# A change to a kernel

A Trainium2 kernel in raw Bass. Each change is traced through the code before it is run; then its result is given, and at the end why.

## The inputs

From the reference program:

~~~python
D_MODEL = 1024
BATCH = 1
SEQ = 1024
DEPTH = 2
DEC_BATCH = 8
DEC_SEQ = 8
PAST_LEN = 8192
PAGE_SIZE = 128
N_MIXERS = 2
N_ATT_LAYERS = (DEPTH + 1) // 2
N_DN_LAYERS = DEPTH // 2
EPS = 1e-6
N_HEADS = 8
HEAD_DIM = D_MODEL // N_HEADS
N_KV_HEADS = 2
GROUP = N_HEADS // N_KV_HEADS
ATT_WIDTH = N_HEADS * HEAD_DIM
IDX_HEADS = 8
IDX_DIM = 64
TOPK_MAX = 256
Q_BLOCK = 128
ATT_SIZES = (ATT_WIDTH, N_KV_HEADS * HEAD_DIM, N_KV_HEADS * HEAD_DIM, IDX_HEADS * IDX_DIM, IDX_DIM, IDX_HEADS, ATT_WIDTH)
ATT_IN = 2 * ATT_WIDTH + 2 * N_KV_HEADS * HEAD_DIM + IDX_HEADS * IDX_DIM + IDX_DIM + IDX_HEADS
DN_HEADS = 8
DN_DK = 128
DN_DV = 128
DN_WIDTH = DN_HEADS * DN_DV
CONV_W = 4
CONV_DIM = 2 * DN_HEADS * DN_DK + DN_WIDTH
CHUNK = 64
DN_IN = CONV_DIM + DN_WIDTH + 2 * DN_HEADS
kernel_name = 'dsa_gated_deltanet_hybrid_step'
_drawn_inputs = setup_inputs
def setup_inputs(seed: int = 0) -> dict:
    key = jax.random.key(seed)
    ks = jax.random.split(key, 24)
    n_pages = PAST_LEN // PAGE_SIZE
    n_pool = (5 * DEC_BATCH * n_pages) // 4
    def nrm(k, shape, scale=1.0):
        return scale * jax.random.normal(k, shape, jnp.float32)
    page_table = jax.random.permutation(ks[7], n_pool)[: DEC_BATCH * n_pages].reshape(DEC_BATCH, n_pages).astype(jnp.int32)
    dt = jnp.exp(jax.random.uniform(ks[20], (N_DN_LAYERS, DN_HEADS), jnp.float32, np.log(1e-3), np.log(1e-1)))
    return {
        'x_prompt': nrm(ks[0], (BATCH, SEQ, D_MODEL)),
        'x_sample': nrm(ks[1], (DEC_BATCH, DEC_SEQ, D_MODEL)),
        'cache_k': nrm(ks[2], (n_pool, PAGE_SIZE, N_ATT_LAYERS, N_KV_HEADS, HEAD_DIM)),
        'cache_v': nrm(ks[3], (n_pool, PAGE_SIZE, N_ATT_LAYERS, N_KV_HEADS, HEAD_DIM)),
        'cache_idx_k': nrm(ks[4], (n_pool, PAGE_SIZE, N_ATT_LAYERS, IDX_DIM)),
        'state_dn_S': nrm(ks[5], (DEC_BATCH, N_DN_LAYERS, DN_HEADS, DN_DK, DN_DV), 0.1),
        'state_dn_conv': nrm(ks[6], (DEC_BATCH, N_DN_LAYERS, CONV_W - 1, CONV_DIM)),
        'page_table': page_table,
        'att_norm': 1.0 + nrm(ks[8], (N_ATT_LAYERS, D_MODEL), 0.05),
        'att_w_in': nrm(ks[9], (N_ATT_LAYERS, D_MODEL, ATT_IN), D_MODEL ** -0.5),
        'att_q_gain': 1.0 + nrm(ks[10], (N_ATT_LAYERS, HEAD_DIM), 0.05),
        'att_k_gain': 1.0 + nrm(ks[11], (N_ATT_LAYERS, HEAD_DIM), 0.05),
        'att_ik_gain': 1.0 + nrm(ks[12], (N_ATT_LAYERS, IDX_DIM), 0.05),
        'att_w_out': nrm(ks[13], (N_ATT_LAYERS, ATT_WIDTH, D_MODEL), ATT_WIDTH ** -0.5),
        'dn_norm': 1.0 + nrm(ks[14], (N_DN_LAYERS, D_MODEL), 0.05),
        'dn_w_in': nrm(ks[15], (N_DN_LAYERS, D_MODEL, DN_IN), D_MODEL ** -0.5),
        'dn_conv_w': nrm(ks[16], (N_DN_LAYERS, CONV_W, CONV_DIM), CONV_W ** -0.5),
        'dn_A_log': jnp.log(jax.random.uniform(ks[17], (N_DN_LAYERS, DN_HEADS), jnp.float32, 1.0, 16.0)),
        'dn_dt_bias': dt + jnp.log(-jnp.expm1(-dt)),
        'dn_o_gain': 1.0 + nrm(ks[18], (N_DN_LAYERS, DN_DV), 0.05),
        'dn_w_out': nrm(ks[19], (N_DN_LAYERS, DN_WIDTH, D_MODEL), DN_WIDTH ** -0.5),
    }
def setup_inputs(seed=0):
    import zlib
    import numpy as np
    out = dict(_drawn_inputs(seed))
    spreads = {}
    factors = {'att_q_gain': 8.0}
    for name, (base, spread) in spreads.items():
        noise = np.random.default_rng([zlib.crc32(name.encode()), seed]).standard_normal(out[name].shape)
        drawn = base * np.exp(spread * noise) if base else spread * noise
        out[name] = __import__('jax').numpy.asarray(drawn.astype(out[name].dtype))
    for name, factor in factors.items():
        out[name] = (out[name] * factor).astype(out[name].dtype)
    return out
~~~

## The kernel

This version passes the check below. Parts that the changes do not touch are left out, as marked.

~~~python
from contextlib import ExitStack
import numpy as np
import concourse.bass as bass
from concourse import mybir
F32 = mybir.dt.float32
I32 = mybir.dt.int32
U32 = mybir.dt.uint32
ALU = mybir.AluOpType
ACT = mybir.ActivationFunctionType
AX = mybir.AxisListType
P = 128
DM = 1024
KT = DM // P
SEQ = 1024
NT = SEQ // P + 1
ROWS = NT * P
DB, DS = 8, 8
NS = DB * DS
# ... lines 19 to 22 left out
H, G, HD = 8, 2, 128
GRP = H // G
IH, ID = 8, 64
TOPK = 256
EPS = 1e-6
NB = SEQ // P
FREE = TOPK // P
# ... lines 30 to 32 left out
BIG = 1e30
Q0, K0, V0 = 0, 1024, 1280
IQ0, IK0, IW0, G0 = 1536, 2048, 2112, 2120
# ... lines 36 to 44 stand in the diff
NGI = PAST // (KEYS * P)
RING = 8
def cols(n):
    return slice(0, NS) if n == 0 else slice(NS + (n - 1) * P, NS + n * P)
def rows(n):
    return slice(0, NS if n == 0 else P)
# ... lines 51 to 60 left out
    def link(ins):
        n[0] += 1
        ins.then_inc(sem, 1)
        eng.wait_ge(sem, n[0])
    return link
def parts_of(i):
    w = (i + 1) * P
    cw = w if w <= 512 else w // 2
    return [(h, a, cw) for h in range(IH) for a in range(0, w, cw)]
def prompt_topk(keep, junk, dve, link):
    def block(i):
        return keep["key_mask"][:, KM[i]:KM[i + 1]]
    cnt, rej, cand, room = (keep[k] for k in ("bs_cnt", "bs_rej", "bs_cand", "bs_room"))
    def count(pair, op, thr):
        a = 0
        for s, i in enumerate(pair):
            w = (i + 1) * P
            ins = dve.tensor_scalar(junk[:, a:a + w], block(i), thr(s), 0.0, op, ALU.add, accum_out=cnt[:, s:s + 1])
            a += w
        link(ins)
    def value(s):
        return cand[:, s:s + 1].bitcast(F32)
    def bit(pair, k):
        if k == 0:
            count(pair, ALU.is_ge, lambda s: 0.0)
            link(dve.tensor_scalar(rej[:], cnt[:], float(TOPK), -1.0, ALU.is_lt, ALU.mult))
            link(dve.tensor_scalar(cand[:], rej[:], 1 << 30, None, ALU.bitwise_xor))
        else:
            b = 31 - k
            count(pair, ALU.is_ge, value)
            link(dve.tensor_scalar(rej[:], cnt[:], float(TOPK), float(1 << b), ALU.is_lt, ALU.mult))
            nxt = 1 << (b - 1) if b else 0
            link(dve.scalar_tensor_tensor(cand[:], cand[:], nxt, rej[:], ALU.bitwise_xor, ALU.bitwise_xor))
    def choose(pair, s):
        if s == 0:
            count(pair, ALU.is_gt, value)
            link(dve.tensor_scalar(room[:], cnt[:], -1.0, float(TOPK), ALU.mult, ALU.add))
        v, w = block(pair[s]), (pair[s] + 1) * P
        same, upto = junk[:, 0:w], junk[:, w:2 * w]
        link(dve.tensor_scalar(same, v, value(s), None, ALU.is_equal))
        link(dve.tensor_tensor_scan(upto, same, same, 0.0, ALU.add, ALU.bypass))
        link(dve.scalar_tensor_tensor(same, upto, room[:, s:s + 1], same, ALU.is_le, ALU.mult))
        link(dve.scalar_tensor_tensor(v, v, value(s), same, ALU.is_gt, ALU.add))
        link(dve.tensor_scalar(v, v, -1.0, BIG, ALU.add, ALU.mult))
    def run(first, last):
        for n in range(first, min(last, len(PAIRS) * UNITS)):
            pair, k = PAIRS[n // UNITS], n % UNITS
            if k < 32:
                bit(pair, k)
            else:
                choose(pair, k - 32)
    return run
def index_project(nc, env):
    d, keep = env["dram"], env["keep"]
    NTRIO = NT // 3
    XR = 3
    NEW = DS // 2
    with ExitStack() as ctx:
        def sb(name, shape, dt=F32):
            return ctx.enter_context(nc.sbuf_tensor(name, shape, dt))
        def sem(name):
            return new_sem(nc, env, "ix_" + name)
        wq = sb("w_iq", [P, KT, IH * ID])
        wk = sb("w_ik", [P, KT, ID + IH])
        gx = sb("gx", [P, DM])
        gik = sb("gik", [P, ID])
        x = sb("x", [P, XR, DM])
# ... lines 128 to 133 stand in the diff
        topj = sb("junk_topk", [P, 2 * 4 * P])
        causal = sb("causal_p", [P, P])
        ssx = sb("ssx", [P, 2, 1])
# ... lines 137 to 149 left out
        tpb = ctx.enter_context(nc.psum_tensor("tp_x", [P, 2, 4, P], F32))
        ikp = ctx.enter_context(nc.psum_tensor("ik_ps", [P, 2, 512], F32))
        iqp = ctx.enter_context(nc.psum_tensor("iq_ps", [P, 2, 512], F32))
        ksp = ctx.enter_context(nc.psum_tensor("key_score", [P, 2, 512], F32))
# ... lines 154 to 160 stand in the diff
        zeroed, ptf_ok, ptb_ok, idx_ok, prep_ok = (sem(s) for s in ("zeroed", "ptf_ok", "ptb_ok", "idx_ok", "prep_ok"))
        pool_chain, dch, iwl_in = sem("pool_chain"), sem("dve_chain"), sem("iwl_in")
        ik_out = [env["stores"]["ik_out0"], env["stores"]["ik_out1"]]
# ... lines 164 to 170 left out
        parts = [(i,) + q for i in range(FREE, NB) for q in parts_of(i)]
        first_part = {i: min(k for k, q in enumerate(parts) if q[0] == i) for i in range(FREE, NB)}
        first_part[NB] = len(parts)
# ... lines 174 to 176 left out
        def _(sp):
            def load(n):
                sp.dma_start(x[:, n % XR, :], d["x_all"][n * P:(n + 1) * P, :]).then_inc(x_in[n % XR], 16)
            def store(n):
                sp.wait_ge(ikk_ok, n + 1)
                sp.dma_start(d["ik_all"][n * P:n * P + rows(n).stop, :], ikk[rows(n), n % 2, 0, :]).then_inc(ik_out[n % 2], 16)
            wv = d["att_w_in"].rearrange("l (k p) n -> p (l k) n", p=P)
            load(0)
            sp.dma_start(ident[:], d["c_ident"]).then_inc(const_in, 16)
# ... lines 186 to 192 stand in the diff
            with nc.allow_non_contiguous_dma(reason="512 page ids"):
                sp.dma_start(pti[:], d["page_table"].rearrange("b (g k) -> k (b g)", k=16)).then_inc(pt_in, 16)
            sp.dma_start(e16[:], d["c_e16"]).then_inc(pt_in, 16)
            sp.dma_start(j8[:], d["c_j8"]).then_inc(pt_in, 16)
            sp.dma_start(delta16[:], d["c_delta16"]).then_inc(pt_in, 16)
            for n in range(NT):
                if n + XR < NT:
                    sp.wait_ge(tp_done, use["T", n] + 2)
# ... lines 201 to 212 left out
            sp.wait_ge(ik_out[0], 16 * ((NT + 1) // 2))
            sp.wait_ge(ik_out[1], 16 * (NT // 2))
        @block.gpsimd
# ... lines 216 to 221 stand in the diff
                if n >= 2:
                    pool.wait_ge(xn_ok, n - 1)
                link(pool.tensor_scalar(msx[:, par, :], ssx[:, par, :], 1.0 / DM, EPS, ALU.mult, ALU.add))
                pool.tensor_tensor(rsx[:, par, :], msx[:, par, :], mhalf[:], ALU.pow).then_inc(rsx_ok, 1)
            def rms_ik(n):
                par = n % 2
                pool.wait_ge(ssi_ok, n + 1)
                if n >= 2:
                    pool.wait_ge(ikk_ok, n - 1)
                link(pool.tensor_scalar(msi[rows(n), par, :], ssi[rows(n), par, :], 1.0 / ID, EPS, ALU.mult, ALU.add))
                pool.tensor_tensor(rsi[rows(n), par, :], msi[rows(n), par, :], mhalf[rows(n), :], ALU.pow).then_inc(rsi_ok, 1)
            for n in range(3):
                rms_x(n)
            pool.memset(bd[:], 0.0)
            pool.memset(wred[:], 0.0).then_inc(zeroed, 1)
            for r in range(NTRIO):
                for n in range(3 * r, 3 * r + 3):
                    if n + 3 < NT:
                        rms_x(n + 3)
# ... lines 241 to 244 left out
        def _(pe):
            def transposes_x(n):
                b = use["T", n]
                pe.wait_ge(xn_ok, n + 1)
                for u in range(2):
                    if b + u >= 2:
                        pe.wait_ge(tp_evac, b + u - 1)
                    for j in range(4):
                        k = 4 * u + j
                        ins = pe.transpose(tpb[:, (b + u) % 2, j, :], x[:, n % XR, k * P:(k + 1) * P], ident[:])
                    ins.then_inc(tp_done, 1)
            def keys(n):
                pe.wait_ge(tp_evac, use["T", n] + 2)
                if n == 0:
                    pe.wait_ge(wk_in, 16)
                if n >= 2:
                    pe.wait_ge(ik_taken, n - 1)
                for k in range(KT):
                    ins = pe.matmul(ikp[rows(n), n % 2, 0:ID + IH], xnT[:, k, cols(n)], wk[:, k, :], start=(k == 0), stop=(k == KT - 1))
                ins.then_inc(ik_done, 1)
            def transpose_ik(n):
                b = use["I", n]
                pe.wait_ge(ikk_ok, n + 1)
                if b >= 2:
                    pe.wait_ge(tp_evac, b - 1)
                m = NS if n == 0 else P
                pe.transpose(tpb[:, b % 2, 0, 0:m], ikk[rows(n), n % 2, :, :].rearrange("p a e -> p (a e)"), ident[0:m, 0:m]).then_inc(tp_done, 1)
            def queries(r):
                a, e = cols(3 * r).start, cols(3 * r + 2).stop
                if r == 0:
                    pe.wait_ge(wq_in, 16)
# ... lines 276 to 280 left out
                        ins = pe.matmul(iqp[:, q % 2, 0:e - a], wq[:, k, g * P:(g + 1) * P], xnT[:, k, a:e], start=(k == 0), stop=(k == KT - 1))
                    ins.then_inc(iq_done, 1)
            def key_scores(i):
# ... lines 284 to 295 stand in the diff
                    if n % 3:
                        keys(n - 1)
                keys(3 * r + 2)
# ... lines 299 to 301 left out
                if r == 0:
                    pe.wait_ge(ptf_ok, 1)
                    pe.matmul(ksp[:, 0, 0:DB * NGI], e16[:], ptf[:], start=True, stop=True).then_inc(ptb_ok, 1)
                    pe.wait_ge(idx_ok, 1)
# ... lines 306 to 311 stand in the diff
        def _(act):
            def square_x(n):
# ... lines 314 to 319 left out
                act.activation(junk[:], x[:, n % XR, :], ACT.Square, accum_out=ssx[:, par, :]).then_inc(ssx_ok, 1)
            def evac_x(n):
                b = use["T", n]
                m = NS if n == 0 else P
                for u in range(2):
                    act.wait_ge(tp_done, b + u + 1)
                    act.copy(xnT[:, 4 * u:4 * u + 4, cols(n)], tpb[:, (b + u) % 2, :, 0:m]).then_inc(tp_evac, 1)
            def take_keys(n):
# ... lines 328 to 330 left out
                act.mul(iw_nat[rows(n), n, :], ikp[rows(n), n % 2, ID:ID + IH], IH ** -0.5 * ID ** -0.5)
                act.copy(ikr[rows(n), n % 2, :], ikp[rows(n), n % 2, 0:ID]).then_inc(ik_taken, 1)
# ... lines 333 to 337 left out
                act.activation(junk_i[rows(n), :], ikr[rows(n), n % 2, :], ACT.Square, accum_out=ssi[rows(n), n % 2, :]).then_inc(ssi_ok, 1)
            def evac_ik(n):
# ... lines 340 to 346 stand in the diff
                    q = 4 * r + g
                    act.wait_ge(iq_done, q + 1)
                    act.copy(iqT[:, g, a:e], iqp[:, q % 2, 0:e - a]).then_inc(iq_ok, 1)
            def relus(i):
                for k in range(first_part[i], first_part[i + 1]):
                    cw = parts[k][3]
# ... lines 353 to 355 left out
                    act.activation(rl[:, k % 2, 0:cw], ksp[:, k % 2, 0:cw], ACT.Relu).then_inc(relu_ok, 1)
# ... lines 357 to 373 left out
        def _(dve):
            link = chain(dve, dch)
            toplink = env["topk_chain"]["link"] = chain(dve, env["topk_chain"]["sem"])
            topk = prompt_topk(keep, topj, dve, toplink)
# ... lines 378 to 380 left out
            def norm_ik(n):
                dve.wait_ge(rsi_ok, n + 1)
                if n >= 2:
                    dve.wait_ge(ik_out[n % 2], 16 * (n // 2))
                    dve.wait_ge(tp_done, use["I", n - 2] + 1)
                for a in range(2):
                    ins = dve.scalar_tensor_tensor(ikk[rows(n), n % 2, a, :], ikr[rows(n), n % 2, :], rsi[rows(n), n % 2, :], gik[rows(n), :], ALU.mult, ALU.mult)
                ins.then_inc(ikk_ok, 1)
            def add_parts(i):
                for k in range(first_part[i], first_part[i + 1]):
                    _, h, a, cw = parts[k]
                    s = key_mask[:, KM[i] + a:KM[i] + a + cw]
                    wh = iw_nat[:, i + 1, h:h + 1]
                    dve.wait_ge(relu_ok, k + 1)
                    if h == 0:
                        dve.tensor_scalar(s, rl[:, k % 2, 0:cw], wh, None, ALU.mult).then_inc(added, 1)
                    else:
                        dve.wait_ge(added, k - len(range(0, (i + 1) * P, cw)) + 1)
                        dve.scalar_tensor_tensor(s, rl[:, k % 2, 0:cw], wh, s, ALU.mult, ALU.add).then_inc(added, 1)
# ... lines 400 to 408 stand in the diff
            for i in range(FREE):
                if i > 0:
                    dve.memset(key_mask[:, KM[i]:KM[i] + i * P], 0.0)
                dve.tensor_copy(key_mask[:, KM[i] + i * P:KM[i + 1]], causal[:])
            for r in range(NTRIO):
# ... lines 414 to 417 left out
                if r == 0:
                    dve.wait_ge(ptb_ok, 1)
                    link(dve.tensor_scalar(idxf[:], ksp[:, 0, 0:DB * NGI], float(RPG), j8[:], ALU.mult, ALU.add))
                    dve.tensor_copy(idx[:].rearrange("p a b -> p (a b)"), idxf[:]).then_inc(idx_ok, 1)
                    dve.wait_ge(zeroed, 1)
                    dve.wait_ge(iq_ok, 4)
                    dve.wait_ge(tp_evac, use["I", 0] + 1)
                    for u in range(2):
                        for hp in range(2):
                            dst = bd[u * 64:(u + 1) * 64, :, u * 64:(u + 1) * 64].rearrange("k b (hh two t) -> k b hh two t", two=2, t=DS)[:, :, :, hp, :]
# ... lines 428 to 434 stand in the diff
                            a, q = 64 * u + DS * b, slice(64 * u, 64 * (u + 1))
# ... lines 436 to 441 stand in the diff
                        topk(*TOPK_IN["index"])
            dve.wait_ge(prep_ok, 1)
def gather_keys(pool, d, keep, k_in, first, last):
    rows = d["cache_idx_k"].rearrange("n (j r) l e -> (n j) (r l e)", r=KEYS)
    for n in range(first, last):
        pool.indirect_dma_start(
            keep["kraw"][:, n % RING, :, :].rearrange("p r e -> p (r e)"), None, rows,
            bass.IndirectOffsetOnAxis(ap=keep["idx_page"][:, n % DB, n // DB:n // DB + 1], axis=0),
        ).then_inc(k_in[n % RING], 16)
def sample_scores(nc, env):
    d, keep = env["dram"], env["keep"]
    HALF = PAST // 2
    NEW = DS // 2
    CW = 512
    with ExitStack() as ctx:
        def sb(name, shape, dt=F32):
            return ctx.enter_context(nc.sbuf_tensor(name, shape, dt))
        def sem(name):
            return new_sem(nc, env, name)
        cmn = sb("new_causal", [P, NEW])
        kTs = sb("kTs", [P, 2, CW])
        rl = sb("relu_s", [P, 2, CW])
        junk = sb("junk_topk_s", [P, 2 * 8 * P])
# ... lines 465 to 468 left out
        ident, scores, bd, wred, ikn, kraw = (keep[k] for k in ("ident", "scores", "iq_blockdiag", "iw_reduce", "ik_new", "kraw"))
# ... lines 470 to 479 left out
        steps = [(gi, half, b) for gi in range(NGI) for half in range(2) for b in range(DB)]
        NSTEP = len(steps)
        def in_turn(c):
            gi, half = c // 2, c % 2
            return scores[:, gi * 1024:(gi + 1) * 1024].rearrange("q (p h r) -> q h r p", h=2, r=4)[:, half]
# ... lines 485 to 492 left out
        def _(pool):
            for n in range(RING, len(loads_of)):
                gb, bb = loads_of[n - RING]
                pool.wait_ge(kT_done, steps.index((gb, 1, bb)) + 1)
                gather_keys(pool, d, keep, k_in, n, n + 1)
        @block.tensor
        def _(pe):
            def turn(j):
                gi, half, b = steps[j]
                n = gi * DB + b
                pe.wait_ge(k_in[n % RING], 16 * (n // RING + 1))
                if j >= 2:
                    pe.wait_ge(kT_ok, j - 1)
                for r in range(4):
                    a = 2 * (4 * half + r)
                    ins = pe.transpose(tps[:, j % 2, r, :], kraw[:, n % RING, a:a + 2, :].rearrange("p r e -> p (r e)"), ident[:])
                ins.then_inc(kT_done, 1)
            def dots(j):
                gi, half, b = steps[j]
# ... lines 512 to 530 left out
            for b in range(DB):
                ins = pe.matmul(sps[:, 0, b * NEW:(b + 1) * NEW], bd[:, b, :], ikn[:, b, :], start=True, stop=True)
            ins.then_inc(s_done, 1)
            pe.wait_ge(relu_ok, NSTEP + 1)
            for b in range(DB):
                ins = pe.matmul(mps[:, 0:NEW], wred[:, b, :], rl[:, 0, b * NEW:(b + 1) * NEW], start=(b == 0), stop=(b == DB - 1))
            ins.then_inc(red_done, 1)
        @block.scalar
        def _(act):
            def keys_out(j):
# ... lines 541 to 543 left out
                act.copy(kTs[:, j % 2, :], tps[:, j % 2, :, :].rearrange("p a b -> p (a b)")).then_inc(kT_ok, 1)
# ... lines 545 to 550 left out
            def scores_out(c):
                act.wait_ge(red_done, DB * (c + 1))
                act.copy(in_turn(c), rps[:, c % 2, :].rearrange("p (r j) -> p r j", r=4)).then_inc(sc_ok, 1)
# ... lines 554 to 563 left out
        def _(dve):
# ... lines 565 to 568 left out
            link(dve.tensor_tensor(scores[:, HALF:HALF + NEW], mps[:, 0:NEW], cmn[:], ALU.add))
def head_project(nc, env, between):
    d, keep = env["dram"], env["keep"]
    m, NC, ACC = NT, 5, 6
    QK = (H + G) * HD
    with ExitStack() as ctx:
        def sb(name, shape, dt=F32):
            return ctx.enter_context(nc.sbuf_tensor(name, shape, dt))
        def sem(name):
            return new_sem(nc, env, "hp_" + name)
        wb = sb("w_qg", [P, KT, 1536])
        gq = sb("gq", [P, HD])
        gqs = sb("gqs", [P, HD])
        gk = sb("gk", [P, HD])
        raw = sb("raw", [P, 2, QK])
        sq = sb("sq", [P, (H + G) // 2, HD])
        sgate = sb("sgate", [P, 2, DM])
        qTb = sb("qTb", [P, H, P])
        junk = sb("junk_topk_h", [P, 2 * 8 * P])
# ... lines 588 to 591 left out
        tpb = ctx.enter_context(nc.psum_tensor("tpb", [P, 2, 4, P], F32))
        acc = ctx.enter_context(nc.psum_tensor("acc", [P, ACC, 512], F32))
        ident, xnT, wa, kT, kTn, v_nat = (keep[k] for k in ("ident", "xnT", "w_kvq", "kT", "kT_new", "v_nat"))
        wa_in, wb_in = env["wa_in"], [sem(f"wb_in{c}") for c in range(3)]
        const_in, gains_ok, pool_chain = sem("const_in"), sem("gains_ok"), sem("pool_chain")
        tp_done, tp_evac, mm_done, raw_ok, ssh_ok, rsh_ok, tanh_ok, acc_rd, nat_ok = (
            sem(s) for s in ("tp_done", "tp_evac", "mm_done", "raw_ok", "ssh_ok", "rsh_ok", "tanh_ok", "acc_rd", "nat_ok"))
# ... lines 599 to 601 left out
        seq = [(n, c) for c in range(NC) for n in range(2)] + [(n, c) for n in range(2, m) for c in range(NC)]
        at = {q: k for k, q in enumerate(seq)}
# ... lines 604 to 613 left out
        def _(pool):
            link = chain(pool, pool_chain)
            link(pool.memset(mhalf[:], -0.5))
            def rms_heads(n):
                q, par = rows(n), n % 2
                pool.wait_ge(ssh_ok, 2 * n + 2)
                if n >= 2:
                    pool.wait_ge(nat_ok, n - 1)
                link(pool.tensor_scalar(msh[q, par, :], ssh[q, par, :], 1.0 / HD, EPS, ALU.mult, ALU.add))
# ... lines 623 to 626 left out
        def _(sp):
# ... lines 628 to 630 left out
            def store(n):
                q, par = rows(n), n % 2
                out = slice(n * P, n * P + q.stop)
                sp.wait_ge(tp_evac, 3 * n + 3)
                sp.dma_start(d["qT_d"][n * P:(n + 1) * P, :].rearrange("p (a b) -> p a b", a=H)[:, :, q], qTb[:, :, q]).then_inc(st[par], 16)
                sp.dma_start(d["k_all"][out, :], raw[q, par, DM:QK]).then_inc(st[par], 16)
# ... lines 637 to 653 left out
        def _(pe):
            def project(n, c):
# ... lines 656 to 662 left out
                    else:
                        pe.wait_ge(acc_rd, gate_at[before])
                w = weights(c)
# ... lines 666 to 692 stand in the diff
            act.dma_start(gq[:], d["att_q_gain"][0:1, :].partition_broadcast(P)).then_inc(const_in, 16)
            act.dma_start(gk[:], d["att_k_gain"][0:1, :].partition_broadcast(P)).then_inc(const_in, 16)
            act.dma_start(wb[:, :, 512:1024], wv[:, :, G0:G0 + 512]).then_inc(wb_in[1], 16)
            def take(n, c):
                q, par = rows(n), n % 2
                act.wait_ge(mm_done, at[n, c] + 1)
                src = acc[q, at[n, c] % ACC, :]
                if c == 0:
                    if n > 1:
                        act.wait_ge(st[par], 16 * NST * (n // 2))
                    act.copy(v_nat[q, n, :], src[:, 256:512])
                    ins = act.copy(raw[q, par, DM:QK], src[:, 0:256])
                else:
                    ins = act.copy(raw[q, par, (c - 1) * 512:c * 512], src)
                ins.then_inc(raw_ok, 1)
            def squares(n):
                q, par = rows(n), n % 2
# ... lines 710 to 712 left out
                for u in range(2):
                    if n + u > 0:
                        act.wait_ge(ssh_ok, 2 * n + u)
                    for j in range((H + G) // 2):
                        h = (H + G) // 2 * u + j
                        ins = act.activation(sq[q, j, :], raw[q, par, h * HD:(h + 1) * HD], ACT.Square, accum_out=ssh[q, par, h:h + 1])
                    ins.then_inc(ssh_ok, 1)
            def tanh(n, c):
                q = rows(n)
                act.wait_ge(mm_done, at[n, c] + 1)
# ... lines 723 to 741 stand in the diff
            squares(0)
            squares(1)
# ... lines 744 to 767 stand in the diff
                for h in range(H + G):
                    r = raw[q, par, h * HD:(h + 1) * HD]
                    ins = dve.scalar_tensor_tensor(r, r, rsh[q, par, h:h + 1], (gqs if h < H else gk)[q, :], ALU.mult, ALU.mult)
                ins.then_inc(nat_ok, 1)
            def gate(n, c):
                q = rows(n)
                v = sgate[q, n % 2, (c - 3) * 512:(c - 2) * 512]
                dve.wait_ge(tanh_ok, gate_at[n, c])
                dve.scalar_tensor_tensor(v, v, 1.0, acc[q, at[n, c] % ACC, :], ALU.add, ALU.mult).then_inc(acc_rd, 1)
            norms(0)
            norms(1)
# ... lines 779 to 791 stand in the diff
    keep = env["keep"]
    scores, top_v, top_i = keep["scores"], keep["top_v"], keep["top_i"]
    state = {}
    def run(dve, first, last):
        link = state.setdefault("link", chain(dve, sem))
# ... lines 797 to 806 left out
def prompt_attend(nc, env, between):
    d, keep = env["dram"], env["keep"]
    ident, kT, v_nat, key_mask, wo = (keep[k] for k in ("ident", "kT", "v_nat", "key_mask", "wo"))
# ... lines 810 to 813 left out
    with ExitStack() as ctx:
        def sb(name, shape, dt=F32):
            return ctx.enter_context(nc.sbuf_tensor(name, shape, dt))
        def sem(name):
            return new_sem(nc, env, name)
        q, gate, x, og = (keep["first_blk"][k] for k in ("q", "gate", "x", "og"))
        lm = sb("lm", [P, LR, SEQ])
# ... lines 821 to 826 left out
        ring = ctx.enter_context(nc.psum_tensor("ring", [P, 2, SEQ], F32))
        tpb = ctx.enter_context(nc.psum_tensor("tp_blk", [P, 2, 4, P], F32))
# ... lines 829 to 840 left out
        tp_done = sem("tpb_done")
        tp_evac = sem("tpb_evac")
# ... lines 843 to 858 left out
        at = {u: n for n, u in enumerate(uses)}
# ... lines 860 to 869 left out
        def _(sp):
            def rows(i):
                return slice((i + 1) * P, (i + 2) * P)
            def load_q(i):
                sp.dma_start(q[:, i % 2, :, :].rearrange("p a b -> p (a b)"), d["qT_d"][rows(i), :]).then_inc(q_in[i % 2], 16)
            def load_gate(i):
                sp.dma_start(gate[:, i % 2, :], d["gate_d"][rows(i), :]).then_inc(g_in[i % 2], 16)
            def load_x(i):
                sp.dma_start(x[:, i % 2, :], d["x_all"][rows(i), :]).then_inc(xb_in[i % 2], 16)
# ... lines 879 to 882 left out
            for i in range(NB):
# ... lines 884 to 893 left out
                if i < 2:
                    sp.dma_start(nxt[:, i, :], d["y1_d"][rows(i), :]).then_inc(x1_in[i], 16)
                if i == NORM_AT - 2:
                    sp.wait_ge(ss_ok, 2)
                    sp.dma_start(nxt[:, 2, :], d["dn_norm"][0:1, :].partition_broadcast(P)).then_inc(gx_in, 16)
# ... lines 899 to 911 left out
        def _(pe):
# ... lines 913 to 918 left out
            def logits(hc):
# ... lines 920 to 922 left out
                dst = claim(("l", hc))
# ... lines 924 to 927 left out
            def turn(t, src, count):
                for n in range(0, count, 4):
                    b = tp_at[t] + n // 4
                    if b >= 2:
                        pe.wait_ge(tp_evac, b - 1)
                    for k in range(n, min(n + 4, count)):
                        ins = pe.transpose(tpb[:, b % 2, k - n, :], src[:, k * P:(k + 1) * P], ident[:])
                    ins.then_inc(tp_done, 1)
# ... lines 936 to 938 left out
            def weigh(hc):
                g = hc % H // GRP
                pe.wait_ge(tp_evac, turned(("p", hc)))
# ... lines 942 to 950 left out
            def out_proj(i):
                dst = claim(("y", i))
                pe.wait_ge(tp_evac, turned(("og", i)))
# ... lines 954 to 976 left out
        def _(act):
# ... lines 978 to 982 left out
            def evac(t, count, dst):
                for n in range(0, count, 4):
                    b, m = tp_at[t] + n // 4, min(4, count - n)
                    act.wait_ge(tp_done, b + 1)
                    out, src = dst[:, n:n + m, :].rearrange("p a b -> p (a b)"), tpb[:, b % 2, 0:m, :].rearrange("p a b -> p (a b)")
                    ins = act.mul(out, src, 0.5) if t[0] == "og" else act.copy(out, src)
                    ins.then_inc(tp_evac, 1)
# ... lines 990 to 1011 left out
        def _(dve):
            link = chain(dve, dv)
            def masked(hc):
# ... lines 1015 to 1017 left out
                if hc >= LR:
                    dve.wait_ge(tp_done, turned(("p", hc - LR)))
# ... lines 1020 to 1022 left out
            def normed(hc):
                i, h = divmod(hc, H)
                if h == 0:
                    dve.wait_ge(g_in[i % 2], 16 * (i // 2 + 1))
                    if i >= 2:
                        dve.wait_ge(tp_done, turned(("og", i - 2)))
# ... lines 1029 to 1031 left out
                dve.scalar_tensor_tensor(og[:, i % 2, h * HD:(h + 1) * HD], ops[:, hc % 2, 0:HD], ri[:, h:h + 1],
                                         gate[:, i % 2, h * HD:(h + 1) * HD], ALU.mult, ALU.mult).then_inc(og_ok, 1)
# ... lines 1034 to 1064 left out
        self.size, self.uses, self.at, self.turn, seen = size, uses, {}, {}, {}
# ... lines 1066 to 1078 left out
def dn_inputs(nc, env, between):
    d, keep = env["dram"], env["keep"]
    ident, xT = keep["ident"], keep["xT"]
    XR = 3
    CH = [(CONV, 512), (CONV + 512, 512), (CONV + 1024, 16)]
    with ExitStack() as ctx:
        def sb(name, shape, dt=F32):
            return ctx.enter_context(nc.sbuf_tensor(name, shape, dt))
        def sem(name):
            return new_sem(nc, env, name)
# ... lines 1089 to 1091 left out
        junk = sb("junk_dn", [P, DM])
# ... lines 1093 to 1098 left out
        tpb = ctx.enter_context(nc.psum_tensor("tp_dn", [P, 2, 4, P], F32))
        acc = ctx.enter_context(nc.psum_tensor("acc_dn", [P, 6, 512], F32))
# ... lines 1101 to 1105 left out
        tp_done, tp_evac = sem("dtp_done"), sem("dtp_evac")
# ... lines 1107 to 1112 left out
        def _(sp):
            def rows(n):
                return slice((n + 1) * P, (n + 2) * P)
            def load(n):
                sp.dma_start(x[n % XR], d["y1_d"][rows(n), :]).then_inc(x_in[n % XR], 16)
# ... lines 1118 to 1124 left out
            sp.dma_start(go[:], d["dn_o_gain"][0:1, :].partition_broadcast(P)).then_inc(once, 16)
            sp.dma_start(al[:], d["dn_A_log"][0:1, :].partition_broadcast(P)).then_inc(once, 16)
            sp.dma_start(dtb[:], d["dn_dt_bias"][0:1, :].partition_broadcast(P)).then_inc(once, 16)
            for n in range(NB):
                if n + XR < NB:
                    sp.wait_ge(tp_done, 2 * (n + 1))
# ... lines 1131 to 1136 left out
                sp.dma_start(d["z_d"][rows(n), :], gz[:, n % 2, :]).then_inc(st[n % 2], 16)
# ... lines 1138 to 1140 left out
        def _(pool):
# ... lines 1142 to 1150 left out
            for n in range(NB):
# ... lines 1152 to 1156 left out
                pool.tensor_tensor(gz[:, n % 2, :].rearrange("p (h e) -> p h e", h=H), th[:, n % 2, :].rearrange("p (h e) -> p h e", h=H),
                                   go[:].unsqueeze(1).broadcast_to([P, H, HD]), ALU.mult).then_inc(gz_ok, 1)
        @block.tensor
        def _(pe):
            def turn(n):
                pe.wait_ge(xn_ok, n + 1)
                for u in range(2):
                    if n >= 1:
                        pe.wait_ge(tp_evac, 2 * n - 1 + u)
                    for j in range(4):
                        ins = pe.transpose(tpb[:, u, j, :], x[n % XR][:, (4 * u + j) * P:(4 * u + j + 1) * P], ident[:])
                    ins.then_inc(tp_done, 1)
            turn(0)
            for n in range(NB):
                if n + 1 < NB:
                    turn(n + 1)
                pe.wait_ge(tp_evac, 2 * n + 2)
# ... lines 1174 to 1184 left out
        def _(act):
            def square(n):
# ... lines 1187 to 1191 left out
                act.activation(junk[:], x[n % XR], ACT.Square, accum_out=ss[:, n % 2, :]).then_inc(ss_ok, 1)
            def evac(n):
                for u in range(2):
                    act.wait_ge(tp_done, 2 * n + u + 1)
                    act.copy(xT[:, 4 * u:4 * u + 4, n * P:(n + 1) * P], tpb[:, u, :, :]).then_inc(tp_evac, 1)
            evac(0)
            for n in range(NB):
# ... lines 1199 to 1208 left out
                act.copy(ba[:, n, :], acc[:, 3 * (n % 2) + 2, 0:16]).then_inc(ba_ok, 1)
# ... lines 1210 to 1223 left out
def conv_attend(nc, env, between):
    d, keep = env["dram"], env["keep"]
    ident, xT, kTn, cw, og = (keep[k] for k in ("ident", "xT", "kT_new", "conv_w", "og_s"))
# ... lines 1227 to 1249 left out
    with ExitStack() as ctx:
        def sb(name, shape, dt=F32):
            return ctx.enter_context(nc.sbuf_tensor(name, shape, dt))
        def sem(name):
            return new_sem(nc, env, name)
# ... lines 1255 to 1301 left out
        acc = ctx.enter_context(nc.psum_tensor("acc_ch", [P, 2, 512], F32))
# ... lines 1303 to 1323 left out
        def _(sp):
# ... lines 1325 to 1329 left out
            for b in range(DB):
                for u in range(2):
                    sp.dma_start(pti[u * NS + b * DS:u * NS + (b + 1) * DS, :],
                                 d["page_table"][b:b + 1, u * NPG // 2:(u + 1) * NPG // 2].partition_broadcast(DS)).then_inc(sel_in, 16)
# ... lines 1334 to 1337 left out
            for g in range(G):
                sp.dma_start(vnew[g * QT:(g + 1) * QT, :, :],
                             d["v_all"][0:NS, g * HD:(g + 1) * HD].rearrange("(t q) e -> q t e", t=NQT)).then_inc(loads, 16)
# ... lines 1341 to 1376 left out
        def _(pe):
            pe.wait_ge(cw_in, 16)
            pe.transpose(lgt[:, 0:4 * NCH], cw_n[:], ident[0:4 * NCH, 0:4 * NCH]).then_inc(cw_t, 1)
# ... lines 1380 to 1394 left out
            def turn(j):
                pe.wait_ge(k_in[j % KR], 16 * (j // KR + 1))
                if j >= 2:
                    pe.wait_ge(kT_ok, j - 1)
                else:
                    pe.wait_ge(gT_ok, 1)
                for g in range(G):
                    ins = pe.transpose(tpk[:, j % 2, g * P:(g + 1) * P], kg[:, j % KR, g * HD:(g + 1) * HD], ident[:])
                ins.then_inc(kT_done, 1)
# ... lines 1404 to 1542 left out
        def _(dve):
# ... lines 1544 to 1546 left out
            def conv(c):
# ... lines 1548 to 1551 left out
                for i in range(4):
                    tap = cw[:, i * NCH + c:i * NCH + c + 1]
                    src = xp[:, c % 2, i:i + SEQ]
# ... lines 1555 to 1593 left out
            def rows():
                link(dve.tensor_tensor(phys2[:, 0, :], phys2[:, 0, :], phys2[:, 1, :], ALU.add))
                link(dve.tensor_copy(phys[:], phys2[NS:, 0, :]))
                link(dve.tensor_tensor(phys[:], phys[:], phys2[0:NS, 0, :], ALU.add))
                dve.scalar_tensor_tensor(phys[:], phys[:], float(PAGE), of[:], ALU.mult, ALU.add).then_inc(phys_ok, 1)
# ... lines 1599 to 1691 left out
def dn_sample(nc, env):
    d, keep = env["dram"], env["keep"]
    ident, og, cw = keep["ident"], keep["og_s"], keep["conv_w"]
# ... lines 1695 to 1701 left out
    with ExitStack() as ctx:
        def sb(name, shape, dt=F32):
            return ctx.enter_context(nc.sbuf_tensor(name, shape, dt))
        def sem(name):
            return new_sem(nc, env, "sm_" + name)
# ... lines 1707 to 1710 left out
        junk = sb("junk_s", [NS, DM])
# ... lines 1712 to 1729 left out
        yp = ctx.enter_context(nc.psum_tensor("y_sample", [P, 2, 512], F32))
        tps = ctx.enter_context(nc.psum_tensor("tp_s", [P, 512], F32))
        bps = ctx.enter_context(nc.psum_tensor("ba_ps", [P, 512], F32))
        acc = ctx.enter_context(nc.psum_tensor("acc_s", [P, 2, 512], F32))
# ... lines 1734 to 1738 left out
        y_done, y_ok, ss_ok, rs_ok, xn_ok, tp_done, xT_ok = (sem(s) for s in ("y_done", "y_ok", "ss_ok", "rs_ok", "xn_ok", "tp_done", "xT_ok"))
# ... lines 1740 to 1784 left out
        def _(pe):
# ... lines 1786 to 1808 left out
            def turn(u):
                pe.wait_ge(row_ok, u + 1)
                pe.wait_ge(cb_ok, 1)
                if u >= 4:
                    pe.wait_ge(x_ok, 1)
                for c in range(4 * u, 4 * u + 4):
                    ins = pe.transpose(cbp[:, u // 2 % 2, (c % CG) * NS:(c % CG + 1) * NS], nat[:, c * P:(c + 1) * P], ident[0:NS, 0:NS])
                if u % 2 == 1:
                    ins.then_inc(tr_done, 1)
            def gates(c):
# ... lines 1819 to 1822 left out
                dst = yp[0:NS, c, :] if c < 2 else bps[0:NS, 0:16]
# ... lines 1824 to 1930 left out
def dn_scan(nc, env):
    d, keep = env["dram"], env["keep"]
    ident, beta, g = keep["ident"], keep["beta"], keep["g"]
    HG = H // 2
    BS = 16
    with ExitStack() as ctx:
        def sb(name, shape, dt=F32):
            return ctx.enter_context(nc.sbuf_tensor(name, shape, dt))
        def sem(name):
            return new_sem(nc, env, "sc_" + name)
        wo = sb("w_out_dn", [P, H, DM])
        S = sb("S_p", [P, H, HD])
# ... lines 1943 to 2171 left out
        def _(pe):
# ... lines 2173 to 2259 left out
            def read_state(n):
                p = n % 2
                if n == 0:
                    pe.wait_ge(s_in, 32)
                    for r in range(2):
                        c = rb.claim(pe, ("XS", n, r))
                        for h in range(HG):
                            for b in range(DB):
                                hh = HG * r + h
                                out = PB[:, c, h * P:(h + 1) * P].rearrange("p (w t) -> p w t", w=2)[:, :, b * DS:(b + 1) * DS]
                                src = qkv[:, p, hh:hh + H + 1:H, b * DS:(b + 1) * DS]
# ... lines 2271 to 2616 left out
def constants():
# ... lines 2618 to 2637 left out
    same = [i // DS == j // DS, np.ones((P, P), bool)]
    def two(f):
# ... lines 2640 to 2649 left out
def build(nc, d):
    with ExitStack() as ctx:
        def sb(name, shape, dt=F32, c=ctx):
            return c.enter_context(nc.sbuf_tensor(name, shape, dt))
        keep = {"ident": sb("ident", [P, P]), "beta": sb("beta", [P, NT, H]), "g": sb("g", [P, NT, H])}
# ... lines 2655 to 2657 left out
        env = {"dram": d, "keep": keep, "stores": stores, "sems": []}
# ... lines 2659 to 2664 left out
        keep["scores"] = late_rows.enter_context(nc.sbuf_tensor("scores", [P, PAST // 2 + DS // 2], F32, side="right"))
        with ExitStack() as att:
# ... lines 2667 to 2670 left out
            env["topk_chain"] = {"sem": new_sem(nc, env, "topk_chain")}
# ... lines 2672 to 2674 left out
            with ExitStack() as index:
# ... lines 2676 to 2680 left out
                keep["w_kvq"] = early.enter_context(nc.sbuf_tensor("w_kvq", [P, KT, 1024], F32, side="right"))
# ... lines 2682 to 2720 left out
    ins = {k: v for k, v in a.items() if k not in ("x_sample", "x_prompt")}
# ... lines 2722 to 2743 left out
~~~

## The check

Each version is built for the chip and then run in the instruction-level simulator with its race detector on. The run must end, and the outputs must be finite and agree with the reference within bounds. A version can fail by a data race, a semaphore race, a deadlock, NaN or inf, wrong values, a read of memory that it has not written, or a refusal by the build. The simulator fills memory that was never written with NaN and refuses most reads of bytes that still belong to an earlier tile.

## Change 1, to the kernel above

~~~diff
--- before.py
+++ after.py
@@ -36,9 +36,9 @@
 ATT_IN = 3144
 PAIRS = ((2, 3), (4, 5), (6, 7))
 UNITS = 34
-TOPK_IN = {"index": (0, 20), "sample_scores": (20, 80), "heads": (80, 102)}
+TOPK_IN = {"index": (0, 4), "index_late": (4, 12), "sample_scores": (12, 75), "heads": (75, 89), "heads_late": (89, 102)}
 NX = 3 * TOPK // 8
-NX_P, NX_B = 46, 78
+NX_P, NX_B = 38, 73
 NX_C = 0
 WR = 3
 KEYS, RPG = 16, 8
@@ -128,6 +128,7 @@
         junk = sb("junk_x", [P, DM])
         junk_i = sb("junk_ik", [P, ID])
         iqT = sb("iqT", [P, IH // 2, NS + SEQ])
+        ikT_odd = sb("ikT_odd", [P, NS + SEQ])
         ikr = sb("ik_raw", [P, 2, ID])
         ikk = sb("ikk", [P, 2, 2, ID])
         rl = sb("relu_parts", [P, 2, 512])
@@ -154,7 +155,7 @@
         ident, xnT, ikT, iw_nat, key_mask = (keep[k] for k in ("ident", "xnT", "ikT", "iw_nat", "key_mask"))
         bd, wred, ikn, idx, kraw = (keep[k] for k in ("iq_blockdiag", "iw_reduce", "ik_new", "idx_page", "kraw"))
         x_in = [sem(f"x_in{i}") for i in range(XR)]
-        wq_in, wk_in, const_in, causal_in, pt_in = (sem(s) for s in ("wq_in", "wk_in", "const_in", "causal_in", "pt_in"))
+        wq_in, wk_in, const_in, gik_in, causal_in, pt_in = (sem(s) for s in ("wq_in", "wk_in", "const_in", "gik_in", "causal_in", "pt_in"))
         ssx_ok, rsx_ok, xn_ok, tp_done, tp_evac = (sem(s) for s in ("ssx_ok", "rsx_ok", "xn_ok", "tp_done", "tp_evac"))
         ik_done, ik_taken, ssi_ok, rsi_ok, ikk_ok, ik_read = (sem(s) for s in ("ik_done", "ik_taken", "ssi_ok", "rsi_ok", "ikk_ok", "ik_read"))
         iq_done, iq_ok, ks_done, relu_ok, added = (sem(s) for s in ("iq_done", "iq_ok", "ks_done", "relu_ok", "added"))
@@ -186,7 +187,7 @@
             sp.dma_start(gx[:], d["att_norm"][0:1, :].partition_broadcast(P)).then_inc(const_in, 16)
             load(1)
             load(2)
-            sp.dma_start(gik[:], d["att_ik_gain"][0:1, :].partition_broadcast(P)).then_inc(const_in, 16)
+            sp.dma_start(gik[:], d["att_ik_gain"][0:1, :].partition_broadcast(P)).then_inc(gik_in, 16)
             sp.dma_start(wk[:], wv[:, :, IK0:G0]).then_inc(wk_in, 16)
             sp.dma_start(wq[:], wv[:, :, IQ0:IK0]).then_inc(wq_in, 16)
             sp.dma_start(causal[:], d["c_causal"]).then_inc(causal_in, 16)
@@ -216,6 +217,8 @@
         def _(pool):
             link = chain(pool, pool_chain)
             link(pool.memset(mhalf[:], -0.5))
+            link(pool.memset(ikT[64:P, :], 0.0))
+            link(pool.memset(ikT_odd[0:64, :], 0.0))
             def rms_x(n):
                 par = n % 2
                 pool.wait_ge(ssx_ok, n + 1)
@@ -284,12 +287,11 @@
                 n = i + 1
                 for k in range(first_part[i], first_part[i + 1]):
                     _, h, a, cw = parts[k]
-                    half = (h % 2) * 64
                     if k >= 2:
                         pe.wait_ge(relu_ok, k - 1)
-                    pe.matmul(ksp[:, k % 2, 0:cw], iqT[half:half + 64, h // 2, cols(n)], ikT[half:half + 64, NS + a:NS + a + cw],
+                    pe.matmul(ksp[:, k % 2, 0:cw], iqT[:, h // 2, cols(n)], (ikT, ikT_odd)[h % 2][:, NS + a:NS + a + cw],
                               start=True, stop=True).then_inc(ks_done, 1)
-            pe.wait_ge(const_in, 48)
+            pe.wait_ge(const_in, 32)
             for r in range(NTRIO):
                 for n in range(3 * r, 3 * r + 3):
                     transposes_x(n)
@@ -306,6 +308,7 @@
                 else:
                     pe.wait_ge(iq_ok, 4 * r + 4)
                     pe.wait_ge(tp_evac, use["I", 3 * r + 2] + 1)
+                    pe.wait_ge(zeroed, 1)
                     for i in score_at[r]:
                         key_scores(i)
         @block.scalar
@@ -340,7 +343,8 @@
                 b = use["I", n]
                 m = NS if n == 0 else P
                 act.wait_ge(tp_done, b + 1)
-                act.copy(ikT[:, cols(n)], tpb[:, b % 2, 0, 0:m]).then_inc(tp_evac, 1)
+                act.copy(ikT[0:64, cols(n)], tpb[0:64, b % 2, 0, 0:m])
+                act.copy(ikT_odd[64:P, cols(n)], tpb[64:P, b % 2, 0, 0:m]).then_inc(tp_evac, 1)
             def take_queries(r):
                 a, e = cols(3 * r).start, cols(3 * r + 2).stop
                 for g in range(4):
@@ -400,9 +404,10 @@
                 dve.wait_ge(added, first_part[i + 1])
                 diag = key_mask[:, KM[i] + i * P:KM[i + 1]]
                 toplink(dve.tensor_tensor(diag, diag, causal[:], ALU.add))
-            dve.wait_ge(const_in, 48)
+            dve.wait_ge(const_in, 32)
             for n in range(3):
                 norm_x(n)
+            dve.wait_ge(gik_in, 16)
             dve.wait_ge(pt_in, 64)
             dve.tensor_copy(ptf[:], pti[:]).then_inc(ptf_ok, 1)
             dve.wait_ge(causal_in, 16)
@@ -428,7 +433,7 @@
                             src = iqT[hp * 64:(hp + 1) * 64, :, 0:NS].rearrange("k hh (b t) -> k b hh t", t=DS)
                             dve.tensor_copy(dst, src)
                         q = slice(64 * u, 64 * (u + 1))
-                        dve.tensor_copy(ikn[q, :, :], ikT[q, 0:NS].rearrange("k (b c two) -> k b c two", c=NEW, two=2)[:, :, :, u])
+                        dve.tensor_copy(ikn[q, :, :], (ikT, ikT_odd)[u][q, 0:NS].rearrange("k (b c two) -> k b c two", c=NEW, two=2)[:, :, :, u])
                     dve.wait_ge(iwl_in, 32)
                     for b in range(DB):
                         for u in range(2):
@@ -436,6 +441,8 @@
                             ins = dve.tensor_scalar(wred[q, b, a:a + DS], delta16[q, u * DS:(u + 1) * DS], iwcol[q, b:b + 1], None, ALU.mult)
                     ins.then_inc(prep_ok, 1)
                 else:
+                    if r == 2:
+                        topk(*TOPK_IN["index_late"])
                     for i in score_at[r]:
                         add_parts(i)
                     if r == 1:
@@ -666,27 +673,29 @@
                 for kk in range(KT):
                     ins = pe.matmul(acc[rows(n), k % ACC, :], xnT[:, kk, cols(n)], w[:, kk, :], start=(kk == 0), stop=(kk == KT - 1))
                 ins.then_inc(mm_done, 1)
-            def turn(n):
-                q, b = rows(n), 3 * n
-                pe.wait_ge(nat_ok, n + 1)
-                for u in range(3):
-                    if b + u >= 2:
-                        pe.wait_ge(tp_evac, b + u - 1)
-                    for j in range(4 if u < 2 else 2):
-                        h = 4 * u + j
-                        ins = pe.transpose(tpb[:, (b + u) % 2, j, q], raw[q, n % 2, h * HD:(h + 1) * HD], ident[q, q])
-                    ins.then_inc(tp_done, 1)
+            def turn(n, u):
+                q, k = rows(n), 3 * n + u
+                if u == 0:
+                    pe.wait_ge(nat_ok, n + 1)
+                if k >= 2:
+                    pe.wait_ge(tp_evac, k - 1)
+                for j in range(4 if u < 2 else 2):
+                    h = 4 * u + j
+                    ins = pe.transpose(tpb[:, k % 2, j, q], raw[q, n % 2, h * HD:(h + 1) * HD], ident[q, q])
+                ins.then_inc(tp_done, 1)
             for c in range(NC):
                 project(0, c)
                 project(1, c)
+                if c >= NC - 2:
+                    turn(0, c - NC + 2)
+            turn(0, 2)
             for n in range(2, m):
-                if n == 2:
-                    turn(0)
                 for c in range(NC):
                     project(n, c)
-                    if c == 2:
-                        turn(n - 1)
-            turn(m - 1)
+                    if 1 <= c <= 3:
+                        turn(n - 1, c - 1)
+            for u in range(3):
+                turn(m - 1, u)
         @block.scalar
         def _(act):
             wv = d["att_w_in"].rearrange("l (k p) n -> p (l k) n", p=P)
@@ -723,19 +732,18 @@
                 if n > 1:
                     act.wait_ge(st[n % 2], 16 * NST * (n // 2))
                 act.activation(sgate[q, n % 2, (c - 3) * 512:(c - 2) * 512], acc[q, at[n, c] % ACC, :], ACT.Tanh, scale=0.5).then_inc(tanh_ok, 1)
-            def evac(n):
-                q, b = rows(n), 3 * n
-                if n > 0:
+            def evac(n, u):
+                q, k = rows(n), 3 * n + u
+                if u == 0 and n > 0:
                     act.wait_ge(st[(n - 1) % 2], 16 * NST * ((n - 1) // 2 + 1))
-                for u in range(3):
-                    act.wait_ge(tp_done, b + u + 1)
-                    src = tpb[:, (b + u) % 2, :, q]
-                    if u < 2:
-                        ins = act.copy(qTb[:, 4 * u:4 * u + 4, q], src)
-                    else:
-                        dst = kTn[:] if n == 0 else kT[:, :, (n - 1) * P:n * P]
-                        ins = act.copy(dst, src[:, 0:2, :])
-                    ins.then_inc(tp_evac, 1)
+                act.wait_ge(tp_done, k + 1)
+                src = tpb[:, k % 2, :, q]
+                if u < 2:
+                    ins = act.copy(qTb[:, 4 * u:4 * u + 4, q], src)
+                else:
+                    dst = kTn[:] if n == 0 else kT[:, :, (n - 1) * P:n * P]
+                    ins = act.copy(dst, src[:, 0:2, :])
+                ins.then_inc(tp_evac, 1)
             for c in range(3):
                 take(0, c)
                 take(1, c)
@@ -744,24 +752,27 @@
             for c in (3, 4):
                 tanh(0, c)
                 tanh(1, c)
+                evac(0, c - 3)
+            evac(0, 2)
             for n in range(2, m):
-                if n == 2:
-                    evac(0)
                 for c in range(NC):
                     if c < 3:
                         take(n, c)
                     else:
                         tanh(n, c)
+                    if 1 <= c <= 3:
+                        evac(n - 1, c - 1)
                     if c == 2:
                         squares(n)
-                        evac(n - 1)
-            evac(m - 1)
+            for u in range(3):
+                evac(m - 1, u)
         @block.vector
         def _(dve):
             dve.wait_ge(const_in, 32)
             dve.tensor_scalar(gqs[:], gq[:], HD ** -0.5, None, ALU.mult).then_inc(gains_ok, 1)
             dve.wait_ge(gains_ok, 1)
-            prompt_topk(keep, junk, dve, env["topk_chain"]["link"])(*TOPK_IN["heads"])
+            topk = prompt_topk(keep, junk, dve, env["topk_chain"]["link"])
+            topk(*TOPK_IN["heads"])
             def norms(n):
                 q, par = rows(n), n % 2
                 dve.wait_ge(rsh_ok, n + 1)
@@ -779,13 +790,18 @@
             for c in (3, 4):
                 gate(0, c)
                 gate(1, c)
-            parts = 2 * (m - 2) - 1
+            parts, (u0, u1) = 2 * (m - 2) - 1, TOPK_IN["heads_late"]
+            search = 2 * (u1 - u0)
+            def beside(k):
+                a, e = ((search + 3 * NX_P) * q // parts for q in (k, k + 1))
+                topk(u0 + min(a, search) // 2, u0 + min(e, search) // 2)
+                between(dve, max(a - search, 0) // 3, max(e - search, 0) // 3)
             for n in range(2, m):
                 k = 2 * (n - 2)
-                between(dve, NX_P * k // parts, NX_P * (k + 1) // parts)
+                beside(k)
                 norms(n)
                 if n < m - 1:
-                    between(dve, NX_P * (k + 1) // parts, NX_P * (k + 2) // parts)
+                    beside(k + 1)
                 gate(n, 3)
                 gate(n, 4)
 def extraction(env, sem):
~~~

### Trace

1. The hunks in order.
- `TOPK_IN` is cut into five ranges. `NX_P, NX_B` become 38, 73.
- New SBUF tensor `ikT_odd` [128, 1088] fp32, and new semaphore `gik_in`.
- SP: the `gik` load increments `gik_in`, not `const_in`.
- Pool: linked memsets of `ikT[64:P, :]` and `ikT_odd[0:64, :]`.
- PE `key_scores`: 128-row operands, `ikT` or `ikT_odd` by head parity. `const_in` wait 32. New `zeroed` wait.
- ACT `evac_ik`: two half-partition copies out of `tpb`.
- DVE: `const_in` wait 32, `gik_in` wait 16, `ikn` source by `u`, `index_late` search at r == 2.
- `head_project`: PE `turn(n, u)` and ACT `evac(n, u)` are split and reordered (`tpb`, `tp_done`, `tp_evac`, `nat_ok`, `st`). DVE gains `beside`.

2. Ranges. `len(PAIRS) * UNITS` = 102. The ranges 0-4-12-75-89-102 tile it. Unit 4 to 11 belong to pair (2, 3), whose scores are complete when `index` runs at r == 1. `count` uses 384 + 512 = 896 columns of the 1024 in `topj`. `index_late` fits.

3. `const_in`. The printed increments are `ident` and `gx`, 16 each, total 32. The old 48 included `gik`, so the count agrees. Both waiters ask for the full 32. `gik` is read in `norm_ik` inside the r loop, after `dve.wait_ge(gik_in, 16)`. No printed PE line reads `gik`. Can one more semaphore exceed a limit? `new_sem` is left out; the growth is one.

4. Score values. `ikk` holds the same 64 values twice (`for a in range(2)`), so the transposed `tpb` has the key in partitions 0:64 and again in 64:128. `iqT[:, h // 2, :]` holds the even head in 0:64 and the odd head in 64:128. Even h uses `ikT` = (key, 0); odd h uses `ikT_odd` = (0, key). Each product equals the old 64-row one. The other half of `iqT` is written by `take_queries` over all partitions, so it is finite and times zero gives zero. Columns read stop at NS + (i+1)·128, all written by `evac_ik` up to tile i+1. `ikn` for u = 1 reads `ikT_odd[64:128, 0:NS]`, written by the second copy, under `tp_evac >= use["I", 0] + 1`.

5. Memsets against PE reads. The zero halves are written by Pool, each linked through `pool_chain`, before `pool.memset(wred...).then_inc(zeroed, 1)`. PE waits `zeroed >= 1` before `key_scores`. A fill at partitions 64:128 or 0:64 of SBUF is legal for GpSimd. ACT writes the opposite halves, so the bytes are disjoint. Who used `ikT` earlier? `index_project` writes it first in the printed code; its allocation in `build` is left out, as is any later reader of `ikT[64:P]`. No printed line outside `index_project` names it.

6. Two copies, one increment. The first copy in `evac_ik` has no increment; `tp_evac` rides on the second. The Trainium skill, PSUM page, states that the ScalarE queue is strict FIFO and that an increment attached to an engine instruction fires on its completion. The first copy precedes that on the same datapath. The two read different partitions and write different tensors, so no same-engine hazard lies between them. Counts of `tp_evac` are unchanged.

7. PE/ACT order at the start. PE: project(0..1, 0..3), turn(0,0), project(0,4), project(1,4), turn(0,1), turn(0,2). `seq` indices: (0,3)=6, (1,3)=7, (0,4)=8, (1,4)=9, slots 0 to 3. With ACC = 6 their predecessors are indices 0 to 3, all takes with c < 3. turn(0,0) waits `nat_ok >= 1`. That needs DVE `topk heads`, then `rsh_ok`, fed by `squares(0)`, which ACT issues after the six takes and before `tanh(0,3)`. No cycle. turn(0,2), k = 2, waits `tp_evac >= 1`: evac(0,0) follows tanh(1,3). turn(0,1), k = 1, writes slot 1 with no wait, its first use.

8. Steady state. at[n, c] = 5n + c for n >= 2; the slot predecessor is index minus 6. project(2,2)=12 needs gate(0,3); project(2,3)=13 gate(1,3); project(3,0)=15 gate(1,4); project(n,4) gate(n-1,3); project(n+1,0) gate(n-1,4). DVE order is beside, norms(n), beside, gate(n,3), gate(n,4). turn(n-1,0) after project(n,1) needs norms(n-1), which needs squares(n-1), issued at c == 2 of the previous tile. ACT evac(n-1,1) precedes squares(n) and needs turn(n-1,1), after project(n,2). For n = 3 that is index 17, predecessor 11 = (2,1), a take. Nothing there waits on norms(n). gate(n,3) needs tanh(n,3), which needs only project(n,3) and the store of n-2. The chain advances.

9. `tpb` slots. turn k writes slot k % 2 after `tp_evac >= k - 1`, the evac of k - 2. ACT evacs run k = 0, 1, 2, 3, ... 26 in order, each after `tp_done >= k + 1`. For n = 8, k = 24, 25, 26 on both engines. Each slot is 4·128·4 = 2048 bytes, one bank, so PE and ACT never share a bank.

10. `raw`, `qTb`, `sgate`. take(n,0) waits `st[par] >= 16·NST·(n // 2)`, the store of n-2. That store waits `tp_evac >= 3(n-2) + 3`, so all transposes of that parity finished. evac(n-2,2) stands at c == 3 of tile n-1, before take(n,0) on ACT. Does the store need something ACT issues later? `sgate` of n-2 needs gate(n-2,4), from tanh(n-2,4), already issued. evac(n-1,0), at c == 1 of tile n, waits for the same store of n-2 before overwriting `qTb`. For n = 2 that is store 0, needing `tp_evac >= 3` and gate(0,4), both reachable. The tail evac(8,0) waits store 7, after evac(7,2) and gate(7,4). The rest of `store` and the SP loop are left out.

11. `beside`. parts = 13, search = 26, total 26 + 114 = 140. Bounds 140q // 13: 0, 10, 21, 32, 43, ... 129, 140. `topk` ranges: 89-94, 94-99, 99-102, then empty. `between`: (0,0), (0,0), (0,2), (2,5), ... (34,38). k runs 0 to 12, n = 8 taking only 12. Both sequences tile their ranges. Are the scores ready for extraction? `sample_scores` is the earlier phase. Do search and extraction collide? The search touches `key_mask`, `junk` and `bs_*` on its own chain; extraction names `scores`, `top_v`, `top_i`. Its body is left out. `chain(dve, sem)` is set up on the first call, empty or not. Unit 89 follows unit 88 through `link` waits.

12. Weighing. No printed line gives a race, a cycle or a wrong index. The riskiest new access is the PE read of the zero halves of `ikT` and `ikT_odd`, closed by `pe.wait_ge(zeroed, 1)` behind the linked memsets. Next is the reuse of `qTb`, closed by the `st` wait in evac. SBUF growth is 4352 bytes per partition, with a total that cannot be formed. The version is expected to pass.

Verdict before the run: it passes the check (chance of passing: 80 in 100).

### Result

The version passed the check. It also gave the right result on a Trainium2 chip.

## Why change 1 passed

A near version failed with a data race:

~~~text
RaceCondition: Serialization hazard (Pool instruction with Q7 core 4 writing SBUF partitions 64-79 then Pool instruction with Q7 core 0 writing SBUF partitions 64-79): the earlier instruction is Pool instruction #12 and engine Pool is only synchronized with Pool instructions through #11 when the current instruction issues; two Q7 cores both reading, or both writing, the same 16 SBUF partitions at the same time can corrupt data and hang the Pool engine (seen on trn2 hardware). Make the Pool engine wait for the earlier instruction's completion before it issues the current one.
Earlier instruction:
[cut]
~~~

From that version to this one:

~~~diff
--- before.py
+++ after.py
@@ -218,4 +218,6 @@
             link = chain(pool, pool_chain)
             link(pool.memset(mhalf[:], -0.5))
+            link(pool.memset(ikT[64:P, :], 0.0))
+            link(pool.memset(ikT_odd[0:64, :], 0.0))
             def rms_x(n):
                 par = n % 2
@@ -234,6 +236,4 @@
             for n in range(3):
                 rms_x(n)
-            pool.memset(ikT[64:P, :], 0.0)
-            pool.memset(ikT_odd[0:64, :], 0.0)
             pool.memset(bd[:], 0.0)
             pool.memset(wred[:], 0.0).then_inc(zeroed, 1)
~~~

The riskiest spot was `pool.memset(ikT[64:P, :], 0.0)`, whose operand starts at partition 64. Q7 cores are counted from the operand's start partition, so core 0 writes partitions 64-79 there, while an operand starting at 0 gives them to core 4.

The deciding rule comes from the message: two cores must not both read or both write the same 16 partitions at once, so Pool must wait for the earlier instruction. The Trainium skill, GPSIMD Engine Reference, states that consecutive Pool instructions are no barrier between cores.

In the near version the memset stood unlinked after `rms_x(2)`. That call ends in `pool.tensor_tensor(rsx[:, par, :], ...).then_inc(rsx_ok, 1)`, on which Pool does not wait. The cut message does not name instruction #12, but this is the only printed Pool instruction before the memset that Pool has not waited for; it starts at partition 0 (core 4 on 64-79) and directly follows the linked `tensor_scalar`, which matches #11.

In the passing version the memset follows `link(pool.memset(mhalf[:], -0.5))` and is itself wrapped in `link`. It starts on an idle Pool and completes before any later start-0 instruction issues.

The same memset stands in both versions; the links protect it here. The unlinked `pool.memset(bd[:], 0.0)` after `rms_x(2)` starts at partition 0, so its core map matches its neighbour's.

The trace in hindsight. The trace reached the outcome without the real risk. Step 5 noted the memsets as "each linked through `pool_chain`" but used that only to order them before PE reads; it never tested their Pool neighbours, and step 12 ranked the PE read riskiest.

Step 8 is false at one value: "project(n,4) gate(n-1,3)" holds from n = 3; project(2,4) is index 14, predecessor 8, gate(0,4). No cycle follows. Two more general statements miss at n = 2: `squares(1)` (step 8) is issued before the tile loop, not at c == 2 of a tile, and `evac(0, 2)` (step 10) stands after the `for c in (3, 4)` loop, not at c == 3 of a tile; both still come early enough on ACT.

Steps 2 (`score_at`), 7 and 8 (the waits in `project`), 10 (`store`) and 11 (extraction) rested on left-out lines. The pass and the chip result settle SBUF space, the added semaphore and later readers of `ikT[64:P]` for these inputs.

To carry over. When a change adds a Pool compute instruction whose operand starts at a partition other than 0, check that Pool waits for completion both before and after it wherever a neighbour covers the same partitions from a different start, even if the tensors differ.
